# A change to a kernel

A Trainium2 kernel in raw Bass. Each change is traced through the code before it is run; then its result is given, and at the end why.

## The inputs

From the reference program:

~~~python
D_MODEL = 1024
BATCH = 1
SEQ = 512
DEPTH = 2
CHUNK = 64
N_META = 16
SSM_GROUP = 16
SSM_GROUPS = D_MODEL // SSM_GROUP
SSM_STATE = 64
SSM_DT_MIN = 1e-3
SSM_DT_MAX = 1e-1
N_HEADS = 16
N_KV_HEADS = 4
HEAD_DIM = 64
Q_PER_KV = N_HEADS // N_KV_HEADS
WINDOW = 128
WINDOW_CHUNKS = WINDOW // CHUNK
QKV_DIM = (N_HEADS + 2 * N_KV_HEADS) * HEAD_DIM
D_FF = -(-8 * D_MODEL // (3 * 256)) * 256
RMS_EPS = 1e-5
NEG_INF = -1e30
kernel_name = "interleaved_s5_swa_sink_hybrid"
_drawn_inputs = setup_inputs
def setup_inputs(seed: int = 0) -> dict:
    key = jax.random.key(seed)
    ks = jax.random.split(key, 24)
    n_ssm = (DEPTH + 1) // 2
    n_att = DEPTH // 2
    f32 = jnp.float32
    nrm = lambda k, shape, s: jax.random.normal(k, shape, f32) * s
    n_idx = jnp.arange(SSM_STATE, dtype=f32)
    return {
        "x": nrm(ks[0], (BATCH, SEQ, D_MODEL), 1.0),
        "meta_tokens": nrm(ks[1], (N_META, D_MODEL), 1.0),
        "ln_mix": 1.0 + nrm(ks[2], (DEPTH, D_MODEL), 0.02),
        "ln_ffn": 1.0 + nrm(ks[3], (DEPTH, D_MODEL), 0.02),
        "ssm_lam_re": -0.5 + nrm(ks[4], (n_ssm, SSM_GROUPS, SSM_STATE), 0.01),
        "ssm_lam_im": math.pi * n_idx[None, None, :] + nrm(ks[5], (n_ssm, SSM_GROUPS, SSM_STATE), 0.01),
        "ssm_log_dt": jax.random.uniform(ks[6], (n_ssm, SSM_GROUPS), f32,
                                         minval=math.log(SSM_DT_MIN), maxval=math.log(SSM_DT_MAX)),
        "ssm_b_re": nrm(ks[7], (n_ssm, SSM_GROUPS, SSM_STATE, SSM_GROUP), (2 * SSM_GROUP) ** -0.5),
        "ssm_b_im": nrm(ks[8], (n_ssm, SSM_GROUPS, SSM_STATE, SSM_GROUP), (2 * SSM_GROUP) ** -0.5),
        "ssm_c_re": nrm(ks[9], (n_ssm, SSM_GROUPS, SSM_GROUP, SSM_STATE), SSM_STATE ** -0.5),
        "ssm_c_im": nrm(ks[10], (n_ssm, SSM_GROUPS, SSM_GROUP, SSM_STATE), SSM_STATE ** -0.5),
        "ssm_d": nrm(ks[11], (n_ssm, D_MODEL), 1.0),
        "ssm_w_glu_a": nrm(ks[12], (n_ssm, D_MODEL, D_MODEL), D_MODEL ** -0.5),
        "ssm_w_glu_b": nrm(ks[13], (n_ssm, D_MODEL, D_MODEL), D_MODEL ** -0.5),
        "attn_w_qkv": nrm(ks[14], (n_att, D_MODEL, QKV_DIM), D_MODEL ** -0.5),
        "attn_b_qkv": nrm(ks[15], (n_att, QKV_DIM), 0.02),
        "attn_sinks": nrm(ks[16], (n_att, N_HEADS), 0.5),
        "attn_w_o": nrm(ks[17], (n_att, N_HEADS * HEAD_DIM, D_MODEL), (N_HEADS * HEAD_DIM) ** -0.5),
        "attn_b_o": nrm(ks[18], (n_att, D_MODEL), 0.02),
        "ffn_w_gate": nrm(ks[19], (DEPTH, D_MODEL, D_FF), D_MODEL ** -0.5),
        "ffn_w_up": nrm(ks[20], (DEPTH, D_MODEL, D_FF), D_MODEL ** -0.5),
        "ffn_w_down": nrm(ks[21], (DEPTH, D_FF, D_MODEL), D_FF ** -0.5),
        "ln_f": 1.0 + nrm(ks[22], (D_MODEL,), 0.02),
    }
def setup_inputs(seed=0):
    import zlib
    import numpy as np
    out = dict(_drawn_inputs(seed))
    spreads = {}
    factors = {'ln_mix': 5.061,
     'ln_ffn': 2.93,
     'ssm_lam_re': 64.0,
     'attn_b_qkv': 2.863,
     'attn_sinks': 64.0,
     'attn_b_o': 19.821,
     'ln_f': 7.964}
    for name, (base, spread) in spreads.items():
        noise = np.random.default_rng([zlib.crc32(name.encode()), seed]).standard_normal(out[name].shape)
        drawn = base * np.exp(spread * noise) if base else spread * noise
        out[name] = __import__('jax').numpy.asarray(drawn.astype(out[name].dtype))
    for name, factor in factors.items():
        out[name] = (out[name] * factor).astype(out[name].dtype)
    return out
~~~

## The kernel

This version passes the check below. Parts that the changes do not touch are left out, as marked.

~~~python
import math
from contextlib import ExitStack
import concourse.bass as bass
from concourse import mybir
F32 = mybir.dt.float32
F32R = mybir.dt.float32r
ALU = mybir.AluOpType
ACT = mybir.ActivationFunctionType
AX_X = mybir.AxisListType.X
P = 128
D = 1024
KB = D // P
SEQ, META = 512, 16
L = SEQ + META
HALF = L // 2
EPS = 1e-5
# ... lines 17 to 21 left out
BATCHES = 8
TA = 8
PB = PAIRS // BATCHES
# ... lines 25 to 34 left out
BLOCKS = SEQ // QB
BAND = 2 * CHUNK
WIN = META + BAND
WINDOWS = SEQ // CHUNK - 1
HALVES = ((0, 0), (0, 1), (1, 0), (1, 1))
ROWS = 32
STEPS = KV_HEADS * BLOCKS
GLU_EARLY = 6
# ... lines 43 to 50 stand in the diff
FF = -(-8 * D // (3 * 256)) * 256
FB = FF // P
DOWN_TILES = ((0, 6), (6, 6), (12, 5), (17, 5))
QUAD_GLU, N_GLU = 0, 4
QUAD_UP = (4, 28)
N_UP = FB // 2
QUAD_DOWN = (QUAD_UP[0] + N_UP, QUAD_UP[1] + N_UP)
N_DOWN = 4
QUAD_KV = QUAD_DOWN[0] + 2 * N_DOWN
# ... lines 60 to 66 left out
def trunk(nc, x, meta_tokens, ln_mix, ln_ffn, lam_re, lam_im, log_dt, b_re, b_im, c_re, c_im,
          ssm_d, w_glu_a, w_glu_b, w_qkv, b_qkv, sinks, w_o, b_o, w_gate, w_up, w_down, ln_f, out):
    ctx = ExitStack()
    with ctx:
# ... lines 71 to 77 left out
        residual = sb("residual", [P, KB, L])
# ... lines 79 to 95 left out
        ones = sb("ones", [P, P])
# ... lines 97 to 101 left out
        mean_sq = sb("mean_sq", [P, 8])
        rstd = sb("rstd", [P, 8])
        banks = ctx.enter_context(nc.psum_tensor("banks", [P, 8, 512], F32))
        y_dram = nc.dram_tensor("y_dram", (BATCHES, T, GROUP, GB, C), F32, kind="Internal").ap()
        k_dram = nc.dram_tensor("k_dram", (BATCHES, PB, 2, GROUP, 2 * T - 1, GROUP), F32, kind="Internal").ap()
# ... lines 107 to 121 left out
        gate = sb("gate", [P, 2, L])
        prod = sb("prod", [P, 2, L])
        square = sb("square", [P, L])
        sq_sum = sb("sq_sum", [P, L])
        rstd_row = sb("rstd_row", [P, L])
        diag = sb("diag", [P, L])
        tokens = ExitStack()
        xt = sb("xt", [C, T, D], scope=tokens)
        tokens.close()
# ... lines 131 to 196 left out
        scaled = sb("scaled", [P, KB, L], scope=last_input)
# ... lines 198 to 209 left out
        w_rounded, w_split, w_used = sem("w_rounded"), sem("w_split"), sem("w_used")
        gate_ready, gate_scaled, pre_ready = sem("gate_ready"), sem("gate_scaled"), sem("pre_ready")
        up_taken, added, a_rounded, a_split = sem("up_taken"), sem("added"), sem("a_rounded"), sem("a_split")
        squared, sq_added = sem("squared"), sem("sq_added")
        mean_summed, mean_taken, rstd_ready = sem("mean_summed"), sem("mean_taken"), sem("rstd_ready")
# ... lines 215 to 235 left out
        scaled_ready, out_tr, out_left, out_right = sem("scaled_ready"), sem("out_tr"), sem("out_left"), sem("out_right")
        half_summed, part_added = sem("half_summed"), sem("part_added")
# ... lines 238 to 240 left out
        def half_tokens(h):
            return slice(META + h * SEQ // 2, META + (h + 1) * SEQ // 2)
# ... lines 243 to 246 left out
        def parts_of(n):
            return [(0, FIRST, 512 - FIRST), (FIRST, L - FIRST, 0)] if n == L else [(META, SEQ, 0)]
        def bank_view(first, n):
            if n != L:
                return banks[:, first, 0:SEQ]
            return banks[:, first:first + 2, :].rearrange("p b c -> p (b c)")[:, 512 - FIRST:512 - FIRST + L]
        def tokens_of(ap, n):
            return ap if n == L else ap[:, META:L]
        def layer_rows(full, short, m, n):
            return rows(full, m, 0, L) if n == L else rows(short, m, 0, SEQ)
        def cols(ap, n):
            return ap.rearrange("p (h c) -> p h c", h=2) if n == L else ap[:, META:L]
        def norm_tiles(n):
            return (88, 6, 0) if n == L else (128, 4, META)
        def rows(ap, m, a=0, e=L):
            return ap[:, m, a:e] if isinstance(m, int) else ap[:, bass.ds(m, 1), a:e].rearrange("p o c -> p (o c)")
        def gain_of(name, m):
            return vecs[:, VEC[name] + m:VEC[name] + m + 1] if isinstance(m, int) else vecs[:, bass.ds(m + VEC[name], 1)]
# ... lines 265 to 276 left out
        def _(sp):
            def load_tile(quad, tile, src, rows=KB, wait=True):
                if wait:
                    sp.wait_ge(w_split, 4 * quad + 2 * tile - 2)
                sp.dma_start(raw[:, tile, 0:rows, :], src).then_inc(raw_loaded[tile], 16)
            def by_rows(w):
                return w.rearrange("(k p) n -> p k n", p=P)
            def place_lags(b):
                sp.wait_ge(k_copied, b + 1)
                sp.dma_start(k_dram[b, :, :, :, T - 1:, :].rearrange("r j q t c -> (r j q) (t c)"),
                             k_lag[:, b % 2].rearrange("p t c -> p (t c)")).then_inc(k_stored, 16)
                if b == 0:
                    sp.wait_ge(zeros_stored, 16)
                if b >= 2:
                    sp.wait_ge(y_ready, b - 1)
                sp.wait_ge(k_stored, 16 * (b + 1))
                for s in range(T):
                    sp.dma_start(
                        k_toep[(T - 1 - s) * GROUP:(T - s) * GROUP, b % 2],
                        k_dram[b, :, :, :, T - 1 - s:2 * T - 1 - s, :].rearrange("r j q t c -> q (r j) (t c)"),
                    ).then_inc(toep_placed, 16)
# ... lines 298 to 302 left out
            for i, (k, w) in enumerate((("b_re", b_re), ("b_im", b_im))):
                sp.dma_start(braw[k][:], w.rearrange("o (r j) n q -> (o r) (j n q)", j=2)).then_inc(bc_loaded[i], 16)
            for i in range(4):
                if i == 2:
                    for n, (k, w) in enumerate((("c_re", c_re), ("c_im", c_im))):
# ... lines 308 to 310 left out
                sp.dma_start(xt[META // T:C, 2 * i:2 * i + 2, :], xv[:, 2 * i:2 * i + 2, :]).then_inc(x_loaded[i], 16)
                sp.dma_start(xt[0:META // T, 2 * i:2 * i + 2, :], mv[:, 2 * i:2 * i + 2, :]).then_inc(x_loaded[i], 16)
# ... lines 313 to 317 left out
                sp.dma_start(d_diag[j * GROUP:(j + 1) * GROUP],
                             ssm_d.rearrange("o (r j q) -> o j r q", j=2, q=GROUP)[:, j].to_broadcast([GROUP, PAIRS, GROUP])).then_inc(consts_loaded, 16)
            sp.dma_start(sink_row[:], sinks[0:1, :].to_broadcast([P, HEADS])).then_inc(consts_loaded, 16)
            for name, v, n in (("ln_ffn0", ln_ffn[0], KB), ("ln_mix1", ln_mix[1], KB), ("ln_ffn1", ln_ffn[1], KB),
                               ("ln_f", ln_f, KB), ("b_o", b_o[0], KB), ("b_qkv", b_qkv[0], 12)):
                sp.dma_start(vecs_row[VEC[name]:VEC[name] + n, :], v.rearrange("(k p) -> k p", p=P)).then_inc(consts_loaded, 16)
# ... lines 324 to 334 stand in the diff
                        sp.wait_ge(gt_split, b - 1)
                        for g in range(GB // 2, GB):
                            sp.dma_start(y_feat[g * GROUP:(g + 1) * GROUP, b % 2],
                                         y_dram[b, :, :, g, :].rearrange("s q c -> q s c")).then_inc(y_placed[b % 2], 16)
                load_tile(i, 0, by_rows(w_glu_b[0])[:, :, 2 * P * i:2 * P * (i + 1)], wait=i > 0)
                load_tile(i, 1, by_rows(w_glu_a[0])[:, :, 2 * P * i:2 * P * (i + 1)], wait=i > 0)
            def load_ffn(layer):
                with sp.Fori(0, N_UP, 1) as i:
                    load_tile(QUAD_UP[layer] + i, 0, by_rows(w_gate[layer])[:, :, bass.ds(i * (2 * P), 2 * P)])
                    load_tile(QUAD_UP[layer] + i, 1, by_rows(w_up[layer])[:, :, bass.ds(i * (2 * P), 2 * P)])
                with sp.Fori(0, N_DOWN, 1) as i:
                    for t, (k0, nk) in enumerate(DOWN_TILES):
                        load_tile(QUAD_DOWN[layer] + 2 * i + t // 2, t % 2,
                                  by_rows(w_down[layer])[:, k0:k0 + nk, bass.ds(i * (2 * P), 2 * P)], rows=nk)
# ... lines 349 to 368 left out
        def _(pool):
# ... lines 370 to 374 left out
            nc.gpsimd.memset(ones[:], 1.0)
# ... lines 376 to 388 left out
            nc.gpsimd.tensor_tensor(rstd[0:C, 0:T], mean_sq[0:C, 0:T], neg_half[0:C, 0:T], ALU.pow).then_inc(rstd0, 1)
            def turns(b):
# ... lines 391 to 402 left out
                nc.gpsimd.tensor_tensor(grid, grid, cross.rearrange("p n a f -> p n (a f)"), ALU.add).then_inc(turn_ready, 1)
            def reads(b):
# ... lines 405 to 415 left out
                nc.gpsimd.tensor_tensor(flat_table, flat_table, cross.rearrange("p n t q -> p n (t q)"), ALU.add).then_inc(read_ready, 1)
# ... lines 417 to 428 left out
            def norm(index, n):
                tt, nt, _ = norm_tiles(n)
                pool.wait_ge(mean_taken, index + 1)
                nc.gpsimd.tensor_tensor(rstd[0:tt, 0:nt], mean_sq[0:tt, 0:nt], neg_half[0:tt, 0:nt],
                                        ALU.pow).then_inc(rstd_ready, 1)
            def feed_forward(layer, n, it0):
                a, e = (0, L) if n == L else (META, L)
                with pool.Fori(0, N_UP, 1) as i:
                    for j in range(2):
                        pool.wait_ge(gate_ready, 2 * i + (2 * it0 + j + 1))
                        nc.gpsimd.tensor_tensor(gate[:, j, a:e], gate[:, j, a:e], rstd_row[:, a:e], ALU.mult).then_inc(gate_scaled, 1)
# ... lines 440 to 442 left out
            pool.wait_ge(w_used, 4 * QUAD_KV)
# ... lines 444 to 446 left out
            for h in range(2):
                pool.wait_ge(mean_taken, 3 + h + 1)
# ... lines 449 to 451 left out
        def _(act):
            def round_weights(quad, off, wait=2, high=w_high):
                quad, off = quad + off // 4, off % 4
                slot, j = off // 2, off % 2
                act.wait_ge(raw_loaded[slot], 16 * (quad + 1))
                if wait:
                    act.wait_ge(w_used, 4 * quad + off + 1 - wait)
# ... lines 459 to 462 left out
            def squares(s):
# ... lines 464 to 466 left out
                nc.scalar.activation(banks[0:C, 6:8, :], xt[:, s, :].rearrange("c (h n) -> c h n", h=2), ACT.Square, accum_out=mean_sq[0:C, s:s + 1]).then_inc(x_squared, 1)
# ... lines 468 to 585 left out
            for b in range(BATCHES - 1):
# ... lines 587 to 591 left out
                if 1 <= b < BATCHES - 2:
                    read_starts(b + 2)
                    lags(b + 1)
                elif b == BATCHES - 2:
# ... lines 596 to 598 left out
                if b + 2 < BATCHES:
                    side(b + 2)
                    front(b + 2)
                if b == BATCHES - 4:
                    round_weights(QUAD_GLU, 0, wait=0)
                if b + 2 == BATCHES - 1:
                    lags(BATCHES - 1)
            for b in range(BATCHES - 2, BATCHES):
                gelu(b)
                store_outputs(b)
                if b == BATCHES - 1:
# ... lines 610 to 612 left out
                if b == BATCHES - 2:
                    round_input(b - 1)
            round_weights(QUAD_GLU, 3, wait=0, high=g_high)
            round_input(BATCHES - 1)
            def updated(k, m, n, gain):
                act.wait_ge(added, k + 1)
                act.wait_ge(sq_added, k)
                a, e = (0, L) if n == L else (META, L)
                if gain != "ln_f":
                    x_m = rows(x1_high, m, 0, SEQ) if gain == "ln_ffn1" else rows(x_high, m, a, e)
                    nc.scalar.mul(x_m, rows(residual, m, a, e), gain_of(gain, m)).then_inc(x_rounded, 1)
                nc.scalar.activation(square[:, a:e], rows(residual, m, a, e), ACT.Square).then_inc(squared, 1)
            def gated(quad, it, func, n):
                for j in range(2):
                    act.wait_ge(w_used, 4 * quad + j + 1)
                    if it > 0:
                        act.wait_ge(up_taken, 2 * it - 1 + j)
                    nc.scalar.activation(tokens_of(gate[:, j], n), bank_view(2 * j, n), func).then_inc(gate_ready, 1)
                    if it > 0:
                        round_weights(quad, 2 + j)
                for j in range(2):
                    round_weights(quad, 4 + j, wait=2 if it > 0 else 4)
            for i in range(N_GLU):
                gated(QUAD_GLU + i, i, ACT.Sigmoid, L)
                for j in range(2):
                    updated(2 * i + j, 2 * i + j, L, "ln_ffn0")
# ... lines 639 to 641 left out
            def feed_forward(layer, n, it0, adds0, index, gain):
                a, e = (0, L) if n == L else (META, L)
                def up(i, first=False):
                    quad = QUAD_UP[layer] + i
                    for j in range(2):
                        round_weights(quad, 2 + j)
                        if first and j == 0:
                            spread_norm(index, n)
                        act.wait_ge(pre_ready, 2 * i + (2 * N_UP * layer + j + 1))
                        nc.scalar.activation(gate[:, j, a:e], gate[:, j, a:e], ACT.Silu).then_inc(gate_ready, 1)
                    for j in range(2):
                        round_weights(quad, 4 + j)
                        act.wait_ge(up_taken, 2 * i + (2 * it0 + j + 1))
                        nc.scalar.copy(layer_rows(a_high, a1_high, 2 * i + j, n), prod[:, j, a:e]).then_inc(a_rounded, 1)
                def down(i, last):
                    quad = QUAD_DOWN[layer] + 2 * i
                    for off in range(6):
                        round_weights(quad, 2 + off)
                    for j in range(2):
                        if not last:
                            round_weights(quad, 8 + j)
                        updated(2 * i + (adds0 + j), 2 * i + j, n, gain)
                up(0, first=True)
                with act.Fori(1, N_UP, 1) as i:
                    up(i)
                if layer == 0:
                    with act.Fori(0, N_DOWN, 1) as i:
                        down(i, False)
                else:
                    with act.Fori(0, N_DOWN - 1, 1) as i:
# ... lines 672 to 684 stand in the diff
                if off == 0:
                    spread_norm(1, L)
                act.wait_ge(kv_scaled, off + 1)
                dst = k_t[:, off, 0, :] if off < 2 else v_t[:, off - 2, :]
                first = VEC["b_qkv"] + HEADS * HD // P + off
                nc.scalar.activation(dst, (gate if off < 2 else prod)[:, off % 2, :], ACT.Identity,
                                     bias=vecs[:, first:first + 1]).then_inc(kv_ready, 1)
            def query_block(i):
# ... lines 693 to 696 left out
                nc.scalar.activation(q_t[:, kv % 2, j, :], gate[:, j, 0:SEQ], ACT.Identity, scale=SCALE,
                                     bias=q_bias[:, i:i + 1]).then_inc(q_ready, 1)
            def exponentials(s):
                b = s % BLOCKS
                act.wait_ge(shifted, s + 1)
                for h, c in HALVES:
                    w = META + CHUNK if b == 0 and c == 0 else WIN
# ... lines 704 to 722 left out
            for h in range(2):
                ins = nc.scalar.copy(v_meta[h * ROWS:h * ROWS + META, :], banks[h * ROWS:h * ROWS + META, 2, 0:KV_HEADS * HD])
# ... lines 725 to 738 left out
            for m in range(KB):
                round_weights(QUAD_WO, 2 + m)
                updated(2 * KB + m, m, SEQ, "ln_ffn1")
            feed_forward(1, SEQ, N_GLU + N_UP, 3 * KB, 2, "ln_f")
            for j in range(4):
                act.wait_ge(rstd_ready, 4 + j // 2)
                act.wait_ge(out_tr, 2 * j + 1)
                nc.scalar.mul(out_row[:, j, 0:D // 2], banks[:, OUT_BANKS[j][0], :], rstd[:, j:j + 1]).then_inc(out_left, 1)
        @block.vector
        def _(dve):
# ... lines 749 to 755 left out
            def split_weights(quad, off, high=w_high, low=w_low):
                quad, off = quad + off // 4, off % 4
                slot, j = off // 2, off % 2
                dve.wait_ge(w_rounded, 4 * quad + (off + 1))
                nc.vector.tensor_tensor(low[:, j], raw[:, slot, :, j * P:(j + 1) * P], high[:, j],
                                        ALU.subtract).then_inc(w_split, 1)
            TT, TS, STT = nc.vector.tensor_tensor, nc.vector.tensor_scalar, nc.vector.scalar_tensor_tensor
            r = {k: v[:] for k, v in row.items()}
            dve.wait_ge(rows_loaded, 48)
            TS(dt_log2[:], dt_log[:], LOG2E, None, ALU.mult).then_inc(dt_arg, 1)
            step(TS(r["lam_re"], r["lam_re"], -1e-4, None, ALU.min))
# ... lines 767 to 779 left out
            TS(r["turns"], r["angle"], 1.0 / (2 * math.pi), ROUND, ALU.mult, ALU.add).then_inc(mag_arg, 1)
# ... lines 781 to 787 left out
            TS(r["abs_angle"], r["abs_angle"], -1.0, math.pi / 2, ALU.mult, ALU.add).then_inc(angle_ready, 1)
# ... lines 789 to 857 left out
            TS(mean_sq[0:C, 0:T], mean_sq[0:C, 0:T], 1.0 / D, EPS, ALU.mult, ALU.add).then_inc(mean_ready0, 1)
# ... lines 859 to 871 left out
            TS(power_im[:, :, 1], by_pair[:, 1], -1.0, None, ALU.mult).then_inc(powers_ready, 1)
# ... lines 873 to 887 left out
            TT(nat["b_im"][:], nat["b_im"][:], nat_t, ALU.add).then_inc(nat_ready, 1)
# ... lines 889 to 911 left out
            step(TT(diag_mask[:], ident[0:2 * GROUP, 0:GROUP], ident[0:2 * GROUP, GROUP:2 * GROUP], ALU.add))
# ... lines 913 to 919 left out
            for b in range(BATCHES):
# ... lines 921 to 929 left out
                TT(v[:, 0], v[:, 0], cross[:, 1], ALU.add)
                step(TT(v[:, 1], v[:, 1], cross[:, 0], ALU.subtract))
                for i in range(2):
                    ins = nc.vector.tensor_tensor_scan(v[:, i], flat(decay_row[:, b % 2]), v[:, i], 0.0, ALU.mult, ALU.add)
# ... lines 934 to 939 left out
                TT(out[:, 1], v[:, 1], cross[:, 0], ALU.add).then_inc(state_ready, 1)
                if b + 2 < BATCHES:
                    make_injection(b + 2)
                if 2 <= b < BATCHES - 2:
                    split_input(b - 2)
                if b == BATCHES - 2:
                    split_weights(QUAD_GLU, 0)
            split_input(BATCHES - 4)
            dve.wait_ge(k_ready, BATCHES)
            split_weights(QUAD_GLU, 1)
            split_input(BATCHES - 3)
            split_input(BATCHES - 2)
            for j in range(2):
                split_weights(QUAD_GLU, 2 + j, g_high, g_low)
            split_input(BATCHES - 1)
            dve.wait_ge(read_ready, BATCHES)
            step(nc.vector.memset(sq_sum[:], 0.0))
            def updated(k, m, n, gain):
                a, e = (0, L) if n == L else (META, L)
                if gain != "ln_f":
                    dve.wait_ge(x_rounded, k + 1)
                    high, low = (x1_high, x1_low) if gain == "ln_ffn1" else (x_high, x_low)
                    x0, x1 = (0, SEQ) if gain == "ln_ffn1" else (a, e)
                    STT(rows(low, m, x0, x1), rows(residual, m, a, e), gain_of(gain, m), rows(high, m, x0, x1),
                        ALU.mult, ALU.subtract).then_inc(x_split, 1)
                else:
                    dve.wait_ge(added, k + 1)
                    TS(rows(scaled, m, a, e), rows(residual, m, a, e), gain_of(gain, m), None, ALU.mult).then_inc(scaled_ready, 1)
                dve.wait_ge(squared, k + 1)
                TT(sq_sum[:, a:e], sq_sum[:, a:e], square[:, a:e], ALU.add).then_inc(sq_added, 1)
            for i in range(N_GLU):
                quad = QUAD_GLU + i
                for j in range(2):
                    split_weights(quad, (2 if i > 0 else 4) + j)
                for j in range(2):
                    dve.wait_ge(w_used, 4 * quad + 2 + j + 1)
                    dve.wait_ge(gate_ready, 2 * i + j + 1)
                    TT(prod[:, j], bank_view(4 + 2 * j, L), gate[:, j], ALU.mult).then_inc(up_taken, 1)
                    dve.wait_ge(up_taken, 2 * i + j + 1)
                    res = residual[:, 2 * i + j].rearrange("p (c s) -> p s c", s=T)
                    TT(res, res, prod[:, j].rearrange("p (s c) -> p s c", s=T), ALU.add).then_inc(added, 1)
                    if i > 0:
                        split_weights(quad, 4 + j)
                for j in range(2):
                    updated(2 * i + j, 2 * i + j, L, "ln_ffn0")
            def norm(index, n):
                tt, nt, _ = norm_tiles(n)
                dve.wait_ge(mean_summed, index + 1)
                TS(mean_sq[0:tt, 0:nt], banks[0:tt, 7, 0:nt], 1.0 / D, EPS, ALU.mult, ALU.add).then_inc(mean_taken, 1)
                nc.vector.memset(sq_sum[:], 0.0)
                dve.wait_ge(rstd_ready, index + 1)
                for t in range(nt):
                    ins = TS(diag[0:tt, t * tt:(t + 1) * tt], ident[0:tt, 0:tt], rstd[0:tt, t:t + 1], None, ALU.mult)
                ins.then_inc(diag_ready, 1)
            def last_mean(h):
                dve.wait_ge(mean_summed, 3 + h + 1)
                TS(mean_sq[:, 2 * h:2 * h + 2], banks[:, 5, 2 * h:2 * h + 2], 1.0 / D, EPS, ALU.mult, ALU.add).then_inc(mean_taken, 1)
            def feed_forward(layer, n, it0, adds0, index, gain):
                a, e = (0, L) if n == L else (META, L)
                def up(i, first=False):
                    quad = QUAD_UP[layer] + i
                    for j in range(2):
                        if first and j == 0:
                            split_weights(quad, 2)
                            dve.wait_ge(rstd_copied, index + 1)
                        dve.wait_ge(w_used, 4 * quad + (j + 1))
                        TT(tokens_of(gate[:, j], n), bank_view(2 * j, n), tokens_of(rstd_row[:], n), ALU.mult).then_inc(pre_ready, 1)
                        if not (first and j == 0):
                            split_weights(quad, 2 + j)
                    for j in range(2):
                        dve.wait_ge(w_used, 4 * quad + (2 + j + 1))
                        dve.wait_ge(gate_scaled, 2 * i + (2 * N_UP * layer + j + 1))
                        TT(tokens_of(prod[:, j], n), bank_view(4 + 2 * j, n), tokens_of(gate[:, j], n), ALU.mult).then_inc(up_taken, 1)
                        split_weights(quad, 4 + j)
                        dve.wait_ge(a_rounded, 2 * i + (2 * N_UP * layer + j + 1))
                        TT(layer_rows(a_low, a1_low, 2 * i + j, n), prod[:, j, a:e], layer_rows(a_high, a1_high, 2 * i + j, n),
                           ALU.subtract).then_inc(a_split, 1)
                def down(i, last):
                    quad = QUAD_DOWN[layer] + 2 * i
                    for off in range(6):
                        split_weights(quad, 2 + off)
                    for j in range(2):
                        dve.wait_ge(w_used, 4 * quad + (6 + j + 1))
                        r_m = rows(residual, 2 * i + j)
                        TT(tokens_of(r_m, n), tokens_of(r_m, n), bank_view(2 * j, n), ALU.add).then_inc(added, 1)
                        if not last:
                            split_weights(quad, 8 + j)
                        updated(2 * i + (adds0 + j), 2 * i + j, n, gain)
                up(0, first=True)
                with dve.Fori(1, N_UP, 1) as i:
                    up(i)
                if layer == 0:
                    with dve.Fori(0, N_DOWN, 1) as i:
                        down(i, False)
# ... lines 1034 to 1059 stand in the diff
            for j in range(2):
                TS(neg_sink[j * HD:(j + 1) * HD], sink_row[j * HD:(j + 1) * HD].rearrange("p (k j h) -> p k j h", k=KV_HEADS, j=2)[:, :, j, :],
                   -1.0, None, ALU.mult)
            for off in range(4):
                split_weights(QUAD_KV, 2 + off)
                if off == 0:
                    dve.wait_ge(rstd_copied, 2)
                dve.wait_ge(w_used, 4 * QUAD_KV + off + 1)
                TT((gate if off < 2 else prod)[:, off % 2], bank_view(2 * off, L), rstd_row[:], ALU.mult).then_inc(kv_scaled, 1)
            def query_block(i):
                dve.wait_ge(w_used, 4 * QUAD_Q + i + 1)
# ... lines 1071 to 1074 left out
                TT(gate[:, i % 2, 0:SEQ], banks[:, i % 2, :], rstd_row[:, META:], ALU.mult).then_inc(q_scaled, 1)
            def softmax_shift(s):
# ... lines 1077 to 1079 left out
                if b == 0:
                    nc.vector.reduce_max(row_max[:, :, 0], sc[:, :, 0, 0:META + CHUNK], AX_X)
# ... lines 1082 to 1087 left out
            def normalize(s):
                b, i = s % BLOCKS, s % 2
                dve.wait_ge(prob_ready, s + 1)
                step(TT(denom[:, i], denom[:, i], sink_exp[:, i], ALU.add))
# ... lines 1092 to 1095 left out
                if b == 0:
                    for c, w in ((0, CHUNK), (1, BAND)):
                        TT(pb[:, :, c, 0:w], prob_e[:, :, c, META:META + w], denom[:, i, :, c:c + 1].to_broadcast([P, 2, w]), ALU.mult)
                else:
                    TT(pb, prob_e[:, :, :, META:], denom[:, i].unsqueeze(3).to_broadcast([P, 2, 2, BAND]), ALU.mult)
                TT(prob_m[:, i, :, 0:META].rearrange("p (h c) k -> p h c k", h=2), prob_e[:, :, :, 0:META],
                   denom[:, i].unsqueeze(3).to_broadcast([P, 2, 2, META]), ALU.mult).then_inc(prob_scaled, 1)
# ... lines 1103 to 1106 left out
            for i in range(FIRST_QUERIES):
                split_weights(QUAD_Q, 2 + i)
                query_block(i)
            dve.wait_ge(pads_cleared, 1)
            for s in range(STEPS + 2):
# ... lines 1112 to 1116 left out
                if s % 2 and s < QUERY_STEPS:
                    i = FIRST_QUERIES + s // 2
                    query_block(i)
                    split_weights(QUAD_Q, 2 + i)
            for m in range(KB):
                dve.wait_ge(w_used, 4 * QUAD_WO + m + 1)
                STT(residual[:, m, META:], banks[:, m % 4, 0:SEQ], vecs[:, VEC["b_o"] + m:VEC["b_o"] + m + 1],
                    residual[:, m, META:], ALU.add, ALU.add).then_inc(added, 1)
                split_weights(QUAD_WO, 2 + m)
                updated(2 * KB + m, m, SEQ, "ln_ffn1")
            norm(2, SEQ)
            feed_forward(1, SEQ, N_GLU + N_UP, 3 * KB, 2, "ln_f")
            for j in range(4):
                if j == 1:
                    last_mean(1)
                dve.wait_ge(rstd_ready, 4 + j // 2)
                dve.wait_ge(out_tr, 2 * j + 2)
                TS(out_row[:, j, D // 2:], banks[:, OUT_BANKS[j][1], :], rstd[:, j:j + 1], None, ALU.mult).then_inc(out_right, 1)
        @block.tensor
        def _(pe):
            def product(quad, off, first_k, nk, xh, xl, bank, n, start=True, stop=True, each=None, w_k=0, used=True, high=w_high, low=w_low, parts=None):
                quad, off = quad + off // 4, off % 4
                j = off % 2
                pe.wait_ge(w_split, 4 * quad + (off + 1))
                parts = parts or parts_of(n)
                for k in range(w_k, w_k + nk):
                    if each:
                        each(k)
                    for w, xx in ((high, xh), (high, xl), (low, xh)):
                        for h, (c0, cn, b0) in enumerate(parts):
                            last_one = k == w_k + nk - 1 and w is low
                            base = -META if xx.shape[2] == SEQ else 0
                            ins = nc.tensor.matmul(banks[:, bank + h, b0:b0 + cn], w[:, j, k, :],
                                                   xx[:, first_k + k, c0 + base:c0 + base + cn],
                                                   start=start and k == 0 and w is high and xx is xh,
                                                   stop=stop and last_one)
                if used:
                    ins.then_inc(w_used, 1)
                return ins
# ... lines 1156 to 1277 left out
            def early_glu(off, k0, k1):
                product(QUAD_GLU, off, 0, k1 - k0, glu_high, glu_low, 2 * off, L, start=k0 == 0, stop=False, used=False,
                        w_k=k0, each=lambda k: pe.wait_ge(gt_split, k + 1))
# ... lines 1281 to 1288 left out
            for b in range(BATCHES - 2):
# ... lines 1290 to 1308 left out
            lags(BATCHES - 1)
            additions(BATCHES - 1)
            for r_ in range(PB):
                outputs(BATCHES - 2, r_)
                early_glu(0, r_, r_ + 1)
            outputs(BATCHES - 1, 0, 1)
            early_glu(0, 4, 5)
            outputs(BATCHES - 1, 2, 3)
            early_glu(0, 5, GLU_EARLY)
            early_glu(1, 0, GLU_EARLY)
            def last_features(k):
                pe.wait_ge(gt_split, k + 1)
                for off in range(2):
                    product(QUAD_GLU, off, 0, 1, glu_high, glu_low, 2 * off, L, start=False, stop=k == KB - 1,
                            w_k=k, used=k == KB - 1)
            last_features(KB - 2)
            pe.wait_ge(k_copied, BATCHES)
            product(QUAD_GLU, 2, 0, GLU_AHEAD, glu_high, glu_low, 4, L, stop=False, used=False, high=g_high, low=g_low)
            last_features(KB - 1)
            product(QUAD_GLU, 2, 0, KB - GLU_AHEAD, glu_high, glu_low, 4, L, start=False, w_k=GLU_AHEAD, high=g_high, low=g_low)
            pe.wait_ge(gelu_ready, BATCHES)
            product(QUAD_GLU, 3, 0, KB, glu_high, glu_low, 6, L, high=g_high, low=g_low)
            for i in range(1, N_GLU):
                for off in range(4):
                    pe.wait_ge(gate_ready if off < 2 else up_taken, 2 * i + (off % 2 - 1))
                    product(QUAD_GLU + i, off, 0, KB, glu_high, glu_low, 2 * off, L)
            def mean(index, n):
                tt, nt, c0 = norm_tiles(n)
                pe.wait_ge(sq_added, KB * (index + 1))
                for t in range(nt):
                    ins = nc.tensor.matmul(banks[0:tt, 7, t:t + 1], sq_sum[:, c0 + t * tt:c0 + (t + 1) * tt], ones[:, 0:1],
                                           start=True, stop=True)
                ins.then_inc(mean_summed, 1)
            def spread(index, n):
                tt, nt, _ = norm_tiles(n)
                pe.wait_ge(diag_ready, index + 1)
                for t in range(nt):
                    o = rstd_banks(n)[:, t // 3, (t % 3) * tt:(t % 3 + 1) * tt] if n == L else rstd_banks(n)[:, t * tt:(t + 1) * tt]
# ... lines 1347 to 1354 stand in the diff
                    ins = nc.tensor.matmul(banks[:, 5, t:t + 1], gate[:, 0, tokens], ones[:, 0:1], start=False, stop=True)
# ... lines 1356 to 1362 stand in the diff
                        ins = nc.tensor.transpose(banks[:, bank, k * P:(k + 1) * P],
                                                  scaled[:, 4 * side + k, META + j * P:META + (j + 1) * P], ident[:])
                    ins.then_inc(out_tr, 1)
            def first_quad(quad, index, n, bank_free, up_free, x=(x_high, x_low)):
                for off in range(4):
                    if off < 2:
                        pe.wait_ge(*bank_free[off])
# ... lines 1370 to 1373 left out
                    product(quad, off, 0, KB, *x, 2 * off, n,
# ... lines 1375 to 1379 left out
            def feed_forward(layer, n, it0, adds0, index, bank_free):
                x = (x_high, x_low) if n == L else (x1_high, x1_low)
                acts = (a_high, a_low) if n == L else (a1_high, a1_low)
                first_quad(QUAD_UP[layer], index, n, bank_free, 2 * it0 - 1 if layer == 0 else None, x)
                with pe.Fori(1, N_UP, 1) as i:
                    for off in range(4):
                        if off < 2:
                            pe.wait_ge(pre_ready, 2 * i + (2 * N_UP * layer + off - 1))
                        else:
                            pe.wait_ge(up_taken, 2 * i + (2 * it0 + off % 2 - 1))
                        product(QUAD_UP[layer] + i, off, 0, KB, *x, 2 * off, n)
                def down(i, offs=8):
                    q = QUAD_DOWN[layer] + 2 * i
                    for off in range(offs):
                        k0, nk = DOWN_TILES[off // 2]
                        if off < 2:
# ... lines 1396 to 1402 stand in the diff
                    with pe.Fori(0, N_DOWN, 1) as i:
                        down(i)
                else:
# ... lines 1406 to 1422 stand in the diff
                if half != 1:
                    if i < 2:
                        pe.wait_ge(kv_scaled, 1)
                    else:
                        pe.wait_ge(q_scaled, i - 1)
                n = KB if half is None else KB // 2
                product(QUAD_Q, i, 0, n, x_high, x_low, i % 2, SEQ, start=half != 1, stop=half != 0,
                        w_k=KB // 2 if half == 1 else 0, used=half != 0)
            def scores(s):
# ... lines 1432 to 1436 left out
                for h, c in HALVES:
# ... lines 1438 to 1440 left out
                    for j in range(2):
                        q = q_t[hs, kv % 2, j, chunk * CHUNK:(chunk + 1) * CHUNK]
                        o = scores_of(s)[j * CHUNK:(j + 1) * CHUNK, h, c]
                        if chunk < 2:
                            ins = nc.tensor.matmul(o[:, 0:META + (chunk + 1) * CHUNK], q, keys[:, 0:META + (chunk + 1) * CHUNK], start=True, stop=True)
                        else:
                            first = META + (chunk - 1) * CHUNK
                            nc.tensor.matmul(o[:, 0:META], q, keys[:, 0:META], start=True, stop=True)
                            ins = nc.tensor.matmul(o[:, META:], q, keys[:, first:first + BAND], start=True, stop=True)
                ins.then_inc(scores_ready, 1)
            def transpose_probs(s):
# ... lines 1452 to 1454 left out
                for i, (h, c) in enumerate(HALVES):
# ... lines 1456 to 1462 left out
            def values(s):
# ... lines 1464 to 1468 left out
                for h in range(2):
                    nc.tensor.matmul(banks[h * HD:(h + 1) * HD, 7, 0:2 * P], v_meta[h * ROWS:h * ROWS + META, vs],
                                     prob_tm[h * ROWS:h * ROWS + META, s % 2].rearrange("k c q -> k (c q)"), start=True, stop=False)
# ... lines 1472 to 1481 left out
            for w in range(WINDOWS):
                for t in range(2):
                    nc.tensor.transpose(banks[:, 4 + w // 2, (w % 2) * 2 * P + t * P:(w % 2) * 2 * P + (t + 1) * P],
                                        v_t[:, t, META + w * CHUNK:META + w * CHUNK + BAND], ident[:])
            for t in range(2):
                for h in range(2):
                    ins = nc.tensor.matmul(banks[h * ROWS:h * ROWS + META, 2, t * P:(t + 1) * P], v_t[:, t, 0:META], ident[:],
# ... lines 1489 to 1493 left out
            for s in range(STEPS + 2):
# ... lines 1495 to 1502 left out
                if s in WO_STEPS:
                    m, k0 = WO_STEPS[s]
                    if k0 == 0:
                        pe.wait_ge(q_scaled, KB - 1 + m)
                    pe.wait_ge(o_split, (k0 // 2 + 1) * BLOCKS)
                    product(QUAD_WO, m, 0, 2, o_high, o_low, m, SEQ, start=k0 == 0, stop=False, w_k=k0, used=False)
            pe.wait_ge(o_split, STEPS)
            for m in range(KB):
                if m >= 4:
                    pe.wait_ge(added, 2 * KB + m - 3)
                if m < 2:
                    product(QUAD_WO, m, 0, KB - WO_EARLY, o_high, o_low, m, SEQ, start=False, w_k=WO_EARLY)
# ... lines 1515 to 1522 stand in the diff
        "ssm_c_re", "ssm_c_im", "ssm_d", "ssm_w_glu_a", "ssm_w_glu_b", "attn_w_qkv", "attn_b_qkv", "attn_sinks",
        "attn_w_o", "attn_b_o", "ffn_w_gate", "ffn_w_up", "ffn_w_down", "ln_f"]
def kernel(**inputs):
    import numpy as _np
    import concourse.bacc as _bacc
    from concourse import mybir as _mybir
# ... lines 1529 to 1535 left out
    args.append(nc.dram_tensor("out", (1, SEQ, D), F32, kind="ExternalOutput").ap())
# ... lines 1537 to 1539 left out
~~~

## The check

Each version is built for the chip and then run in the instruction-level simulator with its race detector on. The run must end, and the outputs must be finite and agree with the reference within bounds. A version can fail by a data race, a semaphore race, a deadlock, NaN or inf, wrong values, a read of memory that it has not written, or a refusal by the build. The simulator fills memory that was never written with NaN and refuses most reads of bytes that still belong to an earlier tile.

## Change 1, to the kernel above

~~~diff
--- before.py
+++ after.py
@@ -43,8 +43,8 @@
 GLU_AHEAD = 3
 FIRST_QUERIES = 3
 QUERY_STEPS = 2 * (KB - FIRST_QUERIES)
-HALF_BANKS = ((1, 3), (0, 2))
-OUT_BANKS = ((4, 6), (7, 1), (3, 2), (0, 5))
+HALF_BANKS = (1, 3)
+OUT_BANKS = ((4, 6), (7, 1), (0, 2), (3, 5))
 WO_STEPS = {QUERY_STEPS + i: (i % 2, 2 * (i // 2)) for i in range(STEPS - QUERY_STEPS)}
 WO_EARLY = 2 * (len(WO_STEPS) // 2)
 SCALE = 1.0 / math.sqrt(HD)
@@ -324,11 +324,12 @@
             sp.wait_ge(zeros_made, 1)
             sp.dma_start(k_dram.rearrange("b r j q t c -> (b r j q) (t c)")[:, 0:(T - 1) * GROUP].rearrange("(p m) n -> p m n", p=P),
                          k_toep[:, 0, 0:BATCHES, 0:(T - 1) * GROUP]).then_inc(zeros_stored, 16)
-            place_lags(0)
+            for b in range(2):
+                place_lags(b)
             sp.wait_ge(u_tr, 8)
             for i in range(N_GLU):
                 if i == 1:
-                    for b in range(1, BATCHES):
+                    for b in range(2, BATCHES):
                         place_lags(b)
                     for b in range(BATCHES - 2, BATCHES):
                         sp.wait_ge(y_stored, 16 * (b + 1))
@@ -672,13 +673,11 @@
                         down(i, False)
                     for off in range(6):
                         round_weights(QUAD_DOWN[layer] + 2 * (N_DOWN - 1), 2 + off)
+                    updated(adds0 + KB - 2, KB - 2, n, gain)
                     for h in range(2):
                         r_h = half_tokens(h)
-                        for j, dst in enumerate((square, gate[:, 0])):
-                            act.wait_ge(added, adds0 + KB - 2 + 2 * h + j + 1)
-                            if j == 0:
-                                act.wait_ge(sq_added, adds0 + KB - 2 + h)
-                            nc.scalar.activation(dst[:, r_h], residual[:, KB - 2 + j, r_h], ACT.Square).then_inc(squared, 1)
+                        act.wait_ge(added, adds0 + KB - 1 + h + 1)
+                        nc.scalar.activation(gate[:, 0, r_h], residual[:, KB - 1, r_h], ACT.Square).then_inc(squared, 1)
             feed_forward(0, L, N_GLU, KB, 0, "ln_mix1")
             for off in range(4):
                 round_weights(QUAD_KV, 2 + off)
@@ -1034,26 +1033,24 @@
                 else:
                     with dve.Fori(0, N_DOWN - 1, 1) as i:
                         down(i, False)
+                    quad = QUAD_DOWN[layer] + 2 * (N_DOWN - 1)
                     for off in range(6):
-                        split_weights(QUAD_DOWN[layer] + 2 * (N_DOWN - 1), 2 + off)
-                    for j in range(2):
-                        dve.wait_ge(w_used, 4 * (QUAD_DOWN[layer] + 2 * (N_DOWN - 1)) + (4 + j + 1))
-                        r_m = rows(residual, KB - 2 + j, META, L)
-                        TT(r_m, r_m, banks[:, 2 * j, 0:SEQ], ALU.add).then_inc(part_added, 1)
+                        split_weights(quad, 2 + off)
+                    dve.wait_ge(w_used, 4 * quad + 6)
+                    r_m = rows(residual, KB - 1, META, L)
+                    TT(r_m, r_m, banks[:, 2, 0:SEQ], ALU.add).then_inc(part_added, 1)
+                    dve.wait_ge(w_used, 4 * quad + 7)
+                    r_m = rows(residual, KB - 2, META, L)
+                    TT(r_m, r_m, banks[:, 0, 0:SEQ], ALU.add).then_inc(added, 1)
+                    dve.wait_ge(part_added, 1)
+                    updated(adds0 + KB - 2, KB - 2, n, gain)
                     for h in range(2):
                         r_h = half_tokens(h)
-                        for j in range(2):
-                            m = KB - 2 + j
-                            dve.wait_ge(part_added, j + 1)
-                            dve.wait_ge(half_summed, 2 * h + j + 1)
-                            TT(residual[:, m, r_h], residual[:, m, r_h], banks[:, HALF_BANKS[h][j], 0:SEQ // 2], ALU.add).then_inc(added, 1)
-                            dve.wait_ge(added, adds0 + KB - 2 + 2 * h + j + 1)
-                            TS(scaled[:, m, r_h], residual[:, m, r_h], gain_of(gain, m), None, ALU.mult).then_inc(scaled_ready, 1)
-                            if j == 0:
-                                dve.wait_ge(squared, adds0 + KB - 2 + 2 * h + 1)
-                                TT(sq_sum[:, r_h], sq_sum[:, r_h], square[:, r_h], ALU.add).then_inc(sq_added, 1)
-                                if h == 1:
-                                    last_mean(0)
+                        dve.wait_ge(half_summed, h + 1)
+                        TT(residual[:, KB - 1, r_h], residual[:, KB - 1, r_h], banks[:, HALF_BANKS[h], 0:SEQ // 2], ALU.add).then_inc(added, 1)
+                        dve.wait_ge(added, adds0 + KB - 1 + h + 1)
+                        TS(scaled[:, KB - 1, r_h], residual[:, KB - 1, r_h], gain_of(gain, KB - 1), None, ALU.mult).then_inc(scaled_ready, 1)
+                    last_mean(0)
             norm(0, L)
             feed_forward(0, L, N_GLU, KB, 0, "ln_mix1")
             norm(1, L)
@@ -1347,8 +1344,8 @@
                     ins = nc.tensor.matmul(o, ones[0:tt, :], diag[0:tt, t * tt:(t + 1) * tt], start=True, stop=True)
                 ins.then_inc(rstd_spread, 1)
             def last_mean(h):
-                pe.wait_ge(sq_added, 4 * KB - 2 + h + 1)
-                pe.wait_ge(squared, 4 * KB - 2 + 2 * h + 2)
+                pe.wait_ge(sq_added, 4 * KB - 1)
+                pe.wait_ge(squared, 4 * KB - 1 + h + 1)
                 for t in range(2 * h, 2 * h + 2):
                     tokens = slice(META + t * P, META + (t + 1) * P)
                     nc.tensor.matmul(banks[:, 5, t:t + 1], sq_sum[:, tokens], ones[:, 0:1], start=True, stop=False)
@@ -1356,7 +1353,7 @@
                 ins.then_inc(mean_summed, 1)
             def out_block(j):
                 for side, bank in enumerate(OUT_BANKS[j]):
-                    pe.wait_ge(scaled_ready, KB - 2 + 2 * (j // 2) + 2)
+                    pe.wait_ge(scaled_ready, KB - 1 + j // 2 + 1)
                     if bank == 5:
                         pe.wait_ge(mean_taken, 5)
                     for k in range(4):
@@ -1396,7 +1393,7 @@
                             pe.wait_ge(added, 2 * i + (adds0 - 1 + off))
                         if off == 2:
                             pe.wait_ge(a_split, 2 * N_UP * (layer + 1))
-                        product(q, off, k0, nk, *acts, 2 * (off % 2), n, start=off < 2, stop=off >= offs - 2)
+                        product(q, off, k0, nk, *acts, 2 * (off % 2), n, start=off < 2, stop=off >= 6 or off == offs - 1)
                 pe.wait_ge(pre_ready, 2 * N_UP * (layer + 1))
                 pe.wait_ge(a_split, 2 * N_UP * (layer + 1) - 2)
                 if layer == 0:
@@ -1406,17 +1403,13 @@
                     with pe.Fori(0, N_DOWN - 1, 1) as i:
                         down(i)
                     down(N_DOWN - 1, 6)
+                    q = QUAD_DOWN[layer] + 2 * (N_DOWN - 1)
                     k0, nk = DOWN_TILES[3]
+                    product(q, 6, k0, nk, *acts, 0, n, start=False)
                     for h in range(2):
                         r_h = half_tokens(h)
-                        for j in range(2):
-                            if h == 1 and j == 1:
-                                last_mean(0)
-                                out_block(0)
-                            if h == 1:
-                                pe.wait_ge(part_added, j + 1)
-                            product(QUAD_DOWN[layer] + 2 * (N_DOWN - 1), 6 + j, k0, nk, *acts, HALF_BANKS[h][j], n,
-                                    used=False, parts=[(r_h.start, SEQ // 2, 0)]).then_inc(half_summed, 1)
+                        product(q, 7, k0, nk, *acts, HALF_BANKS[h], n, used=False,
+                                parts=[(r_h.start, SEQ // 2, 0)]).then_inc(half_summed, 1)
             feed_forward(0, L, N_GLU, KB, 0, [(gate_ready, 2 * N_GLU - 1), (gate_ready, 2 * N_GLU)])
             first_quad(QUAD_KV, 1, L, [(added, 2 * KB - 1), (added, 2 * KB)], None)
             def query_block(i, half=None):
@@ -1515,8 +1508,10 @@
                 else:
                     product(QUAD_WO, m, 0, KB, o_high, o_low, m % 4, SEQ)
             feed_forward(1, SEQ, N_GLU + N_UP, 3 * KB, 2, [(added, 2 * KB + 5), (added, 2 * KB + 7)])
+            last_mean(0)
+            out_block(0)
+            last_mean(1)
             out_block(1)
-            last_mean(1)
             out_block(2)
             out_block(3)
 _INS = ["x", "meta_tokens", "ln_mix", "ln_ffn", "ssm_lam_re", "ssm_lam_im", "ssm_log_dt", "ssm_b_re", "ssm_b_im",
~~~

### Trace

1. Hunks in order.
 - Constants: `HALF_BANKS = (1, 3)`, and `OUT_BANKS` rows 2 and 3 become (0,2) and (3,5).
 - SP: `place_lags(1)` moves ahead of `u_tr` and the first GLU loads (k_toep slot 1, k_dram[1]; k_copied, k_stored, toep_placed).
 - ScalarE tail: row KB-2 goes whole through `updated`; row KB-1 is squared in halves into gate[:,0] (added, sq_added, squared).
 - VectorE tail: bank 2 into row 7 (part_added), bank 0 into row 6 (added), `updated`, two half adds from banks 1 and 3, then `last_mean(0)`.
 - PE `last_mean` and `out_block`: new counts.
 - PE `down`: new stop rule. Tail: `product(q, 6)` into bank 0 with start=False, then two halves of product 7.
 - PE end: means and output blocks in a new order.

2. SP: can the earlier `place_lags(1)` deadlock? It waits `k_copied` ≥ 2 and then k_stored ≥ 32. For b=1 the y_ready wait is skipped. What it now delays is the `u_tr` wait and GLU weight loads. The first printed consumer of those weights is `round_weights(QUAD_GLU, 0, wait=0)` at b = BATCHES-4 = 4. In ScalarE's loop `lags(b + 1)` at b=1 is already batch 2, so batch 1 comes earlier. The constants and x loads precede it on SP. No cycle appears. The lines that increment k_copied are left out.

3. Data: slot b%2 = 1 gets its first write. The zero source is slot 0, and place_lags(0) waits `zeros_stored`. The source k_dram[1] is covered by k_stored ≥ 32 and by zeros_stored. Could slot 1 lie over xt, which `u_tr` guards? The raw tiles do need that guard. Slot 0 is already written before `u_tr`, and a tensor placed after `tokens.close()` starts at or above the base of xt, so slot 1 could meet xt only if slot 0 did too. The allocation line itself is left out.

4. Can toep_placed be met by mixed increments? Batches 0 and 1 add 8 × 16 each. The Trainium skill's DMA page warns that two DMAs in flight on one semaphore can pass a wait early. Between batches 1 and 2 SP waits y_ready ≥ 1, k_copied ≥ 3 and k_stored. The new pair has k_copied ≥ 2 and a full k_dram store and wait between. The consumer's wait is left out, so this stays a small risk.

5. Weights in the tail: FB=22, N_UP=11, QUAD_DOWN[1]=39, so q=45. Offsets 0..5 bring w_used to 4q+6. `product(q, 6)` has used=True, giving 4q+7, which VectorE awaits. ScalarE rounds offsets 2..7. Offset 7 needs w_used ≥ 4q+6, which offset 5 supplies. No circular wait.

6. Accumulation: bank 0 takes offsets 0, 2, 4, 6. Offset 0 starts it; `stop=off >= 6 or off == offs - 1` with offs=6 leaves offset 4 open, and product 6 has start=False and default stop. Bank 2 takes 1, 3, 5, and offset 5 stops it. With offs=8 the rule equals the old one. Product 7 starts afresh in bank 1 (tokens 0..255) and bank 3 (256..511), with base -META because a1 has SEQ columns. Row 7 = residual + bank 2 + bank 1 or 3; row 6 = residual + bank 0. No term is lost or doubled.

7. Counts, adds0=24. The loop leaves added=30, squared=30, sq_added=30, scaled_ready=6.
 - Bank 0 add: added 31. ScalarE `updated(30, 6)` waits added 31 and sq_added 30; squared 31. VectorE: scaled_ready 7, then squared 31 awaited, sq_added 31.
 - h=0: half_summed 1, added 32, scaled_ready 8, squared 32. h=1: half_summed 2, added 33, scaled_ready 9, squared 33.
 - PE `last_mean(h)`: sq_added ≥ 31, squared ≥ 32+h. `out_block(j)`: scaled_ready ≥ 8, 8, 9, 9. All match.
 - mean_taken: three norms, then 4 and 5. Pool's waits for 4 and 5 hold.

8. Same-engine hazards on VectorE: row 7's partial add is followed by `dve.wait_ge(part_added, 1)` before the half adds; each TS waits `added`. sq_sum's previous write is reached through ScalarE's sq_added ≥ 30 and squared ≥ 31. The second square half writes columns that last_mean(0) does not read. gate[:,0] is free because its up-stage readers finished before added 32.

9. Banks. VectorE reads bank 2 at 4q+6 while PE writes bank 0; it reads bank 0 at 4q+7 while PE writes bank 1; it reads bank 1 while PE writes bank 3. out_block(1) reuses bank 1 after scaled_ready 8, which follows its read. out_block(2) reuses 0 and 2, and out_block(3) reuses 3, after scaled_ready 9. Bank 5 for block 3 waits mean_taken 5. ScalarE and VectorE read different banks of each pair.

10. Deadlock at the end? VectorE's last_mean(0) needs mean_summed 4, and PE gives that from squared 32. VectorE at j=0 needs out_tr 2, and PE gives it with scaled_ready 8. last_mean(1) needs squared 33, then mean_summed 5 releases VectorE at j=1. It flows.

11. Bank 5 between the two means: VectorE reads `banks[:, 5, 0:2]` after mean_summed 4; PE's last_mean(1) writes columns 2:4. Is the read ordered first? squared 33 follows the h=1 add, which VectorE issues before `last_mean(0)`. In the old code last_mean(0) stood before the final add, so squared ordered it. Now neither sq_added 31, squared 33 nor scaled_ready 8 covers the read. The ordering on this bank is lost. The Trainium skill's PSUM page says same bank × quadrant accesses in one cycle collide, even on disjoint columns.

12. Would they meet? Bytes are disjoint, and start=True clears bits, not data, so the values read stay right. After half_summed 2, VectorE has a 256-column add and a 256-column multiply, roughly 0.8 µs in all, and then a two-column read. PE has four small matmuls and then eight fp32 128×128 transposes in out_block(0) before touching bank 5 again, likely over 1 µs after mean_summed 4. The read normally ends first. This is a possible bank conflict on an adverse schedule, not a byte race.

13. Weighing: values, counts, bank reuse and waits close. The riskiest new access is PE's write of bank 5 columns 2:4 beside the VectorE read of 0:2. No semaphore closes it; only disjoint columns and the transposes of `out_block(0)` before `last_mean(1)` keep them apart. A checker ordering whole banks would report it as a data race. Second is the shared toep_placed. The forecast leans to a pass, with a bank conflict as the main alternative.

Verdict before the run: it passes the check (chance of passing: 64 in 100).

### Result

The version failed with a data race.

~~~text
PsumBankConflict: PSUM bank conflict (core 0): PE WRITE(banks) and the earlier DVE READ(banks) both use PSUM bank 5, partitions 0-31, and nothing orders them: the earlier instruction is DVE instruction #840 and engine PE is only synchronized with DVE instructions through #838.
Prior Instruction I-3053 : DVE TensorScalarPtr wait:S[mean_summed]>=4 out=[dt.float32@mean_sq_set:[[8, 128], [1, 2]]] in=[dt.float32@banks_set+2560:[[4096, 128], [1, 2]], 0.0009765625, 0.00001] op0=AluOpType.mult reverse0=False op1=AluOpType.add reverse1=False apply_transpose=False is_tensor_scalar_addr=False is_scalar_tensor_tensor=False is_tensor_tensor_scan=False negate_second_output=False  update:S[mean_taken]++1
Current Instruction I-7384 :  PE Matmult wait:S[squared]>=33 out=[dt.float32@banks_set+2562:[[4096, 128], [1, 1]]] in=[dt.float32@ones_set:[[128, 128], [1, 1]], dt.float32@sq_sum_set+272:[[528, 128], [1, 128]]] start_tensor_calc=True stop_tensor_calc=False tile_size=(128, 128) tile_position=(0, 0) 
  F
~~~

## Trying a fix

Step 11 found this fault. DVE #840 is `last_mean(0)` reading `banks[:, 5, 0:2]`; the PE Matmult, after `squared` 33, writes column 2. #838 is the h=1 add, so that read stays uncovered. PE needs `mean_taken` 4 before its second mean.

~~~diff
--- before.py
+++ after.py
@@ -1347,4 +1347,5 @@
                 pe.wait_ge(sq_added, 4 * KB - 1)
                 pe.wait_ge(squared, 4 * KB - 1 + h + 1)
+                pe.wait_ge(mean_taken, 3 + h)
                 for t in range(2 * h, 2 * h + 2):
                     tokens = slice(META + t * P, META + (t + 1) * P)
~~~

The three norms bring `mean_taken` to 3 and VectorE's `last_mean(0)` brings it to 4, so the h=1 matmuls follow the read of bank 5. The count of 4 needs only `mean_summed` 4, which PE gave earlier, so no cycle appears; at h=0 the wait for 3 already holds. The fifth increment comes after both waits. What remains is a fault hidden behind this one, but the other printed bank uses close. Chance of passing: 90 in 100.

The patched version passed the check.

The run confirms that the wait orders PE's second mean after VectorE's read of bank 5; it was not run on a chip. This is a cure, giving up the overlap of that read with `last_mean(1)`. "needs only `mean_summed` 4" is false: VectorE must first pass both half adds, so `half_summed` 2 and `added` 33 too, all reachable. VectorE's `last_mean(0)` could instead move before its second half add, so that `squared` 33 would cover the read as before the change; that was not run.

## Why change 1 failed

The Trainium skill's PSUM page decides the case: ordering is owed per bank × quadrant, disjoint columns included. Before the change, the last half add's `added` increment followed the read, and ScalarE's last square waited for it.

On a chip the page reports PSUM_COLLISION and wrong reads if the accesses coincide. The eight transposes of `out_block(0)` stand between PE's two means and wait for nothing at or after the read, so only timing decides whether the accesses overlap; this was not run on a chip.

The trace in hindsight. Step 11 found the exact pair and showed that no wait orders it. Steps 12 and 13 then discounted it by estimated durations ("The read normally ends first") and forecast a pass, although the check runs a race detector, which asks for an ordering and not for a likely time. Step 13 itself wrote "No semaphore closes it", which already decided the case. Step 12's "so the values read stay right" is also unsound: the PSUM page measured wrong data in colliding reads even on disjoint columns. For the same reason the disjoint columns that step 13 counts as a separation keep nothing apart.

Step 9 treated bank 5 only for `out_block(3)` and missed the two means meeting in it. The shared `toep_placed` of step 4 is the same in the patched version, and the check found no fault there; the consumer's wait is in left-out lines.

To carry over. When a PSUM access moves on its engine, recheck each access, read or write, that another engine makes to the same bank and quadrant, disjoint columns included. A wait, or a chain of waits, must put one of the two after the completion of the other, and an estimate of elapsed time cannot stand in for it.
